# A change to a kernel

A Trainium2 kernel in raw Bass. Each change is traced through the code before it is run; then its result is given, and at the end why.

## The inputs

From the reference program:

~~~python
D_MODEL = 1024
BATCH = 1
SEQ = 256
DEPTH = 1
DEC_BATCH = 8
DEC_SEQ = 16
PAST_LEN = 128
CHUNK = 64
ATT_HEADS = 16
ATT_HEAD_DIM = 64
ATT_KV_HEADS = 4
ATT_WIDTH = ATT_HEADS * ATT_HEAD_DIM
KV_WIDTH = ATT_KV_HEADS * ATT_HEAD_DIM
IDX_HEADS = 4
IDX_DIM = 64
TOPK_MAX = 256
Q_BLOCK = 128
ROPE_THETA = 500000.0
ROPE_FRACTION = 4
SSM_D_INNER = 2 * D_MODEL
SSM_HEAD_DIM = 64
SSM_HEADS = SSM_D_INNER // SSM_HEAD_DIM
SSM_GROUPS = 4
SSM_D_STATE = 128
CONV_WIDTH = 4
CONV_DIM = SSM_D_INNER + 2 * SSM_GROUPS * SSM_D_STATE
N_BRANCHES = 2
IN_SPLITS = (ATT_WIDTH, KV_WIDTH, KV_WIDTH, IDX_HEADS * IDX_DIM, IDX_DIM, IDX_HEADS,
             SSM_D_INNER, CONV_DIM, SSM_HEADS, N_BRANCHES * D_MODEL)
IN_DIM = sum(IN_SPLITS)
PEER_HEADS = 8
PEER_NKEYS = 128
PEER_EXPERTS = PEER_NKEYS * PEER_NKEYS
PEER_QDIM = 256
PEER_TOPK = 16
PEER_BLOCK = 256
DN_ALPHA = (2.0 * DEPTH) ** 0.25
DN_BETA = (8.0 * DEPTH) ** -0.25
LN_EPS = 1e-5
RMS_EPS = 1e-5
NEG_INF = -1e30
~~~

The reference program's inputs, by name, type and shape:

~~~text
x_prompt: float32 [1, 256, 1024]
x_sample: float32 [8, 16, 1024]
cache_k: float32 [1, 8, 128, 4, 64]
cache_v: float32 [1, 8, 128, 4, 64]
cache_kidx: float32 [1, 8, 128, 64]
state_conv: float32 [1, 8, 3, 3072]
state_ssm: float32 [1, 8, 32, 64, 128]
w_in: float32 [1, 1024, 9060]
b_gate: float32 [1, 2048]
conv_w: float32 [1, 4, 3072]
conv_b: float32 [1, 3072]
dt_bias: float32 [1, 32]
a_log: float32 [1, 32]
d_skip: float32 [1, 32]
ssm_norm_w: float32 [1, 2048]
w_attn_br: float32 [1, 1024, 1024]
w_ssm_br: float32 [1, 2048, 1024]
w_out: float32 [1, 1024, 1024]
ln1_g: float32 [1, 1024]
ln1_b: float32 [1, 1024]
peer_wq: float32 [1, 1024, 2048]
peer_keys1: float32 [1, 128, 128]
peer_keys2: float32 [1, 128, 128]
peer_u: float32 [1, 16384, 1024]
peer_v: float32 [1, 16384, 1024]
ln2_g: float32 [1, 1024]
ln2_b: float32 [1, 1024]
~~~

## The kernel

This version passes the check below. Parts that the changes do not touch are left out, as marked.

~~~python
from contextlib import ExitStack, contextmanager
import numpy as np
import concourse.bass as bass
from concourse import mybir
from concourse.alu_op_type import AluOpType as ALU
ACT = mybir.ActivationFunctionType
F32 = mybir.dt.float32
U32 = mybir.dt.uint32
AX_X = mybir.AxisListType.X
ds = bass.ds
P = 128
D = 1024
KC = D // P
TILES = 3
TOK = TILES * P
SEQ, DEC_B, DEC_S, PAST = 256, 8, 16, 128
HEADS, HD, KVH, REP = 16, 64, 4, 4
# ... lines 18 to 20 left out
DI, SH, G, N = 2048, 32, 4, 128
CONV, CW = 3072, 4
CC = CONV // P
PH, NK, PTOP = 8, 128, 16
# ... lines 25 to 28 left out
LOG_SCALE = HD ** -0.5
# ... lines 30 to 33 left out
O_GATE = O_DT + SH
SEG = DEC_S + CW - 1
ROWS = DEC_B * (CW - 1) + CW + 1
VR, SR = 4, 2
WB = 2
RING = 3
SLOTS = RING * WB
# ... lines 41 to 53 stand in the diff
    t = np.arange(P)
    parts = {}
    parts["ident"] = np.eye(P)
    stream = t // DEC_S
# ... lines 58 to 77 left out
    half = rd // 2
    inv = np.float32(500000.0) ** (-(np.arange(half, dtype=np.float32) * np.float32(2)) / np.float32(rd))
    pos = np.stack([t, P + t, PAST + t % DEC_S], 1).astype(np.float32)
# ... lines 81 to 85 left out
    at, cols = 0, []
# ... lines 87 to 93 left out
class Steps:
    def __init__(self, tick, limit, places):
        self.tick, self.limit, self.places, self.n, self.seen = tick, limit, places, 0, []
    def run(self, times):
        for _ in range(times):
# ... lines 99 to 101 left out
    def at(self, place):
        share = self.places(place)
        self.run(share[self.seen.count(place) % len(share)])
        self.seen.append(place)
# ... lines 106 to 109 left out
class Count:
    def __init__(self, sem, start=0, step=1):
        self.sem, self.n, self.step = sem, start, step
# ... lines 113 to 116 left out
    def take(self, eng):
        self.n += 1
        eng.wait_ge(self.sem, self.n * self.step)
    def upto(self, eng):
        eng.wait_ge(self.sem, self.n * self.step)
class Own:
    def __init__(self, eng, sem):
        self.eng, self.step = eng, Count(sem)
        self.last = self.step
    def __call__(self, ins, signal=None):
        self.last = self.step if signal is None else signal
# ... lines 128 to 132 left out
        self.n, self.t, self.streams, self.first = n, TILE[n], TILE[n] == 2, n == 0
# ... lines 134 to 136 left out
def build(nc, a, out, where):
    ctx = ExitStack()
    with ctx:
# ... lines 140 to 144 left out
        def const(name):
            at, shape = where[name]
# ... lines 147 to 150 left out
        ident, tri, same, adm, nadm, id64 = (const(k) for k in ("ident", "tri", "same", "adm", "nadm", "id64"))
        blk, par, parcol, pair, cos, sin, iota = (const(k) for k in ("blk", "par", "parcol", "pair", "cos", "sin", "iota"))
# ... lines 153 to 155 left out
        headp = sb("headp", 3 * SH)
# ... lines 157 to 163 left out
        def take(words):
            v = BIG[:, big[0]:big[0] + words]
            big[0] += words
            return v
        xT = take(KC * P).rearrange("p (k t) -> p k t", k=KC)
        C, YD, B, Z, GX, W = take(CC * P), take(3584), take(2048), take(2048), take(2048), take(4864)
# ... lines 170 to 177 left out
        gate = take(TILES * P)
# ... lines 179 to 183 left out
        xc = C.rearrange("p (c t) -> p c t", c=CC)
        yTv = C[:, 0:2048].rearrange("p (k t) -> p k t", k=16)
        sc, cand = C[:, 0:2048], C[:, 2048:3072]
        ya, attnT, xbt = YD[:, 0:D], YD[:, D:2 * D].rearrange("p (k t) -> p k t", k=KC), YD[:, D:D + 2560]
        tails, qp = YD[:, 0:3072], YD[:, 0:2048]
        qkv = y = B
        x2, ln2 = B[:, D:2 * D], B.rearrange("p (a n) -> p a n", a=2)
        qT = Z.rearrange("p (c t) -> p c t", c=16)
        x1 = GX[:, 0:D]
# ... lines 193 to 199 stand in the diff
            big[0] = zone
            if q.streams:
                q.xraw2 = take(CC * q.raw)
                big[0] = zone
                q.kT = take(5 * P).rearrange("p (v t) -> p v t", v=5)
                q.own = slice(0, P)
                q.kcT = take(5 * 512).rearrange("p (v j s) -> p v j s", v=5, j=4)
            else:
                q.xraw2 = take(CC * q.raw)
                big[0] = zone
                q.kT, q.own = carried_k, slice(q.t * P, q.t * P + P)
            q.xraw = q.xraw2.rearrange("p (c t) -> p c t", c=CC)
            q.qn = take(512).rearrange("p (r t) -> p r t", r=REP)
# ... lines 213 to 219 stand in the diff
            q.PT = take(1024).rearrange("p (h r t) -> p h r t", h=2, r=REP)
            if q.streams:
                q.qm = take(512).rearrange("p (r t) -> p r t", r=REP)
                q.tail = take(CC * q.nrow).rearrange("p (c j) -> p c j", c=CC)
                far = [take(D) for _ in range(2)]
# ... lines 225 to 227 left out
                q.rtmp = [take(160) for _ in range(4)]
            else:
                assert big[0] <= LAY
                q.rtmp = [W[:, 3200 + 160 * i:3360 + 160 * i] for i in range(4)]
            big[0] = zone
            q.xdt = [take(512) for _ in range(2)]
            q.xdtd = [take(512) for _ in range(2)]
# ... lines 235 to 260 left out
        ts16 = tiny(128).rearrange("p (h k) -> p h k", h=PH)
        pos, phi = tiny(128, U32), tiny(128, U32)
        phf, e1, e2 = tiny(128), tiny(128), tiny(128)
        room[0] = [small[:, :], 0]
        s8 = tiny(8)
        dtr, dtv, dta, dtu, dtw, av = (tiny(SH) for _ in range(6))
        acs, ex = tiny(2 * SH), tiny(3 * SH)
        negA = tiny(SH)
# ... lines 269 to 282 left out
        conv_done, silu_done, tails_ready = sem("conv_done"), sem("silu_done"), sem("tails_ready")
        rope_done, cache_in = sem("rope_done"), sem("cache_in")
# ... lines 285 to 287 left out
        dt_e, dt_v = sem("dt_steps_by_act"), sem("dt_steps_by_dve")
        a_ready, sum_ready, ex_ready = sem("a_ready"), sem("sums_ready"), sem("decays_ready")
        gates_ready = sem("gates_ready")
# ... lines 291 to 299 left out
        keys_in, score_e, score_v = sem("keys_in"), sem("ts_shifted"), sem("ts_exp")
        idx_ready = sem("idx_ready")
# ... lines 302 to 306 left out
        before, nv, ns = {}, 0, 0
        for q in passes:
# ... lines 309 to 311 left out
            for name, v, w in [("x", 0, 2), ("conv", 0, CONVS), ("rows", 3 * q.first, 0), ("dt", 0, 1), ("qkv", 0, 4),
# ... lines 313 to 317 left out
                nv, ns = nv + v, ns + w
# ... lines 319 to 322 left out
        def _(sp):
            def load_x(q, dst, done):
                src = a["x_sample"].rearrange("b s n -> (b s) n") if q.streams else a["x_prompt"][0][q.t * P:(q.t + 1) * P]
                sp.dma_start(dst, src).then_inc(done, 16)
# ... lines 327 to 331 left out
            def load(source, released):
                for h in range(2):
                    b = count[0] % 4
                    count[0] += 1
                    if free[b] is not None:
                        sp.wait_ge(*free[b])
                    sp.dma_start(wbuf[b], source[:, HALF * h:HALF * h + HALF, :]).then_inc(w_in_sem[b], 16)
# ... lines 339 to 345 left out
            def old_state(c):
                sp.dma_start(passes[0].sst[c % STATES], old[c]).then_inc(old_in[c % STATES], 16)
            def store_new_rows(q):
                t = q.t
                if t != 0:
                    sp.wait_ge(sb_drained, SR + before[q.n, "attention"][1])
                    dst = out["s_conv"][0].rearrange("b j n -> (b j) n") if t == 2 else out["p_conv"][0, 0]
                    sp.dma_start(dst, tails[0:q.nrow, :]).then_inc(tails_out[q.n], 16)
                sp.wait_ge(rope_done, q.n + 1)
                for name, o, n in (("k", O_K, 256), ("v", O_V, 256), ("kidx", O_KI, 64)):
# ... lines 356 to 361 left out
                    sp.dma_start(dst, qkv[:, o:o + n]).then_inc(kv_out[q.n], 16)
            sp.dma_start(ident, a["table"][:, 0:P]).then_inc(const_in, 16)
            load_x(passes[0], x1, x_in[0])
            for q in passes:
                n = q.n
                at = {name: before[n, name] for name in ("conv", "qkv", "z", "ya", "ym", "out", "wq")}
                for i in range(CONVS):
                    load(wtile(w_in, O_XBC + 512 * i), (sb_filled, at["conv"][1] + i + 1))
                    if q.first and i == 1:
                        sp.dma_start(rowsin[0:24, :], a["state_conv"][0].rearrange("b j n -> (b j) n")).then_inc(rows_in, 16)
                        sp.dma_start(rowsin[24:28, :], a["conv_w"][0]).then_inc(rows_in, 16)
                        sp.dma_start(rowsin[28:29, :], a["conv_b"]).then_inc(rows_in, 16)
                        sp.dma_start(normin[0:16, :], a["ssm_norm_w"][0].rearrange("(c p) -> c p", p=P)).then_inc(rows_in, 16)
                    if q.first and i == 4:
                        sp.dma_start(cst[:, P:], a["table"][:, P:]).then_inc(const_in, 16)
# ... lines 377 to 387 stand in the diff
                    sp.dma_start(q.keys2[:, 1, :], a["peer_keys2"][0]).then_inc(keys_in, 16)
                for j in range(8):
                    if q.first and j == 2:
# ... lines 391 to 393 left out
                    load(wtile(w_in, O_Z + 512 * j if j < 4 else O_GATE + 512 * (j - 4)),
                         (fill_done, j + 1) if q.first else (sb_filled, at["z"][1] + j + 1))
                for b in range(2):
                    load(wtile(a["w_attn_br"][0], 512 * b), (vb_filled, at["ya"][0] + b + 1))
                if not q.first:
                    store_new_rows(q)
                for i in range(2):
# ... lines 401 to 405 left out
                    if q.first:
                        sp.wait_ge(vb_filled, before[n, "ssd"][0])
                        for c in range(SOON, STATES):
                            old_state(c)
                        for c in range(16):
                            sp.wait_ge(new_ready, 2 * (c + 1))
                            sp.dma_start(new[c], q.sst[c % STATES]).then_inc(new_out[c % STATES], 16)
                            if 1 <= c and c - 1 + STATES < 16:
                                k = (c - 1) % STATES
                                sp.wait_ge(new_out[k], 16 * ((c - 1) // STATES + 1))
                                old_state(c - 1 + STATES)
                        for k in range(STATES):
                            sp.wait_ge(new_out[k], 16 * (16 // STATES))
                    if q.t == 1:
                        sp.wait_ge(sb_drained, SR + before[n, "yT"][1])
                        sp.dma_start(out["p_ssm"][0, 0].rearrange("(c h) q n -> (h q) c n", h=2),
                                     pso.rearrange("p (c n) -> p c n", c=16)).then_inc(pso_out, 16)
                    sp.wait_ge(y_done, n + 1)
                    for k, name in enumerate(("ln1_g", "ln1_b")):
                        sp.dma_start(ln1[:, k, :], a[name][0].partition_broadcast(P)).then_inc(ln1_in[n], 16)
                    sp.wait_ge(sb_filled, before[n, "ym"][1])
# ... lines 427 to 429 left out
                if n + 1 < TILES:
                    sp.wait_ge(mixed_ready, 2 * (n + 1))
# ... lines 432 to 434 left out
            sp.wait_ge(h_ready, TILES)
            for i, name in enumerate(("ln2_g", "ln2_b")):
                sp.dma_start(ln2[:, i, :], a[name][0].partition_broadcast(P)).then_inc(ln2_in, 16)
            for n, t in enumerate(TILE):
                dst = out["y_sample"].rearrange("b s n -> (b s) n") if t == 2 else out["y_prompt"][0][t * P:(t + 1) * P]
                sp.wait_ge(y_out_ready, n + 1)
                sp.dma_start(dst, yout[n]).then_inc(y_out, 16)
            sp.wait_ge(pso_out, 16)
            for q in passes:
                sp.wait_ge(kv_out[q.n], 16 * 3)
                if q.t:
                    sp.wait_ge(tails_out[q.n], 16)
            sp.wait_ge(y_out, 16 * TILES)
        @block.gpsimd
        def _(pool):
            for i, name in enumerate(("dt_bias", "a_log", "d_skip")):
                pool.dma_start(headp[:, i * SH:(i + 1) * SH], a[name][0].partition_broadcast(P)).then_inc(par_in, 16)
            pool.dma_start(wdt, a["w_in"][0][:, O_DT:O_DT + SH].rearrange("(k p) n -> p k n", p=P)).then_inc(wdt_in, 16)
            table_u, table_v = a["peer_u"][0], a["peer_v"][0]
            def gather(table, slot, col, done):
# ... lines 455 to 462 stand in the diff
                        k = b % RING * WB + j
                        gather(table_u, uslot[k], WB * b + j, u_in[k])
                c = b - 2
# ... lines 466 to 472 left out
        def _(pe):
            vf, vd = Count(vb_filled), Count(vb_drained)
            sf, sd = Count(sb_filled), Count(sb_drained)
            loaded = [Count(s, step=16) for s in w_in_sem]
            tile_at = [0]
            mm = nc.tensor.matmul
# ... lines 479 to 495 left out
            def tick(k):
# ... lines 497 to 499 left out
                if b % BLOCKS == 0:
                    if b == 0:
                        pe.wait_ge(fill_kept, FILLS)
                    else:
                        pe.wait_ge(acc_read, b // BLOCKS)
# ... lines 505 to 510 left out
            steps = Steps(tick, 0, tick_places)
# ... lines 512 to 548 left out
            def turn(dst, src, ids):
                return nc.tensor.transpose(dst, src, ids)
# ... lines 551 to 574 left out
            def mixer(q):
# ... lines 576 to 616 left out
                if t != 0:
                    if q.streams:
                        pe.wait_ge(tails_ready, 1)
                    for c in range(6):
                        dst = sbank()
                        for i in range(4):
                            src = q.tail[:, 4 * c + i, :] if q.streams else q.xraw[:, 4 * c + i, P:P + 3]
                            last = turn(dst[0:q.nrow, i * P:(i + 1) * P], src, ident)
# ... lines 625 to 628 left out
                dst = sbank()
                for v in range(KVH):
                    last = mm(dst[0:64, v * P:(v + 1) * P], qkv[:, O_K + v * HD:O_K + (v + 1) * HD], ident, start=True, stop=True)
                sf.give(last)
# ... lines 633 to 643 stand in the diff
                def turn_q(o):
                    dst = vbank()
                    for r in range(REP):
                        for half in range(2 if q.streams else 1):
                            last = mm(dst[64 * half:64 * half + 64, r * P:(r + 1) * P],
                                      qkv[:, o + r * HD:o + (r + 1) * HD], ident, start=True, stop=True)
                    vf.give(last)
                def dot_keys(v):
                    for pr in range(2):
                        dst = vbank()
                        for r in (2 * pr, 2 * pr + 1):
                            o = (r % 2) * 256
                            if t < 2:
                                last = mm(dst[:, o:o + q.keys], q.qn[0:64, r, :], q.kT[0:64, v, 0:q.keys], start=True, stop=True)
# ... lines 658 to 721 left out
                pe.wait_ge(silu_done, q.n + 1)
# ... lines 723 to 738 left out
                def decays(g):
                    dst = vbank()
                    vf.give(mm(dst[:, 0:P], xc[:, 16 + g, :], xc[:, 20 + g, :], start=True, stop=True))
                    for half in range(2):
                        dst = vbank()
                        for i in range(4):
                            hh = g * 8 + half * 4 + i
# ... lines 746 to 830 left out
                def scores(quarters, ring, bank):
# ... lines 832 to 835 left out
                    for quarter in quarters:
                        dst = bank()
                        for i in range(4):
                            last = mm(dst[:, i * P:(i + 1) * P], qT[:, 4 * quarter + i, :], keysT[:, i % 2, :],
                                      start=True, stop=True)
                        ring.give(last)
                phase("wq")
                for j in range(2):
                    product(xT, sf, sbank)
# ... lines 845 to 863 stand in the diff
            steps.limit = TICKS
            for _ in range(LATE):
                steps.at("last")
            places.append(steps.seen)
            steps.run(TICKS)
        @block.scalar
        def _(act):
            sf, sd = Count(sb_filled), Count(sb_drained, start=SR)
# ... lines 872 to 876 left out
            def f(o, i, func=ACT.Copy, **kw):
                return nc.scalar.activation(o, i, func, **kw)
# ... lines 879 to 882 left out
            def tick(k):
                if 1 <= k <= TOTAL:
# ... lines 885 to 887 left out
                    for j in range(WB):
                        last = f(diag[:, (k - 1) % DIAGS * WB + j, :], id64, scale=w8[(k - 1) % 2][:, j:j + 1])
# ... lines 890 to 895 left out
            steps = Steps(tick, 0, tick_places)
            def kept(j):
                return (Z if j < 4 else GX)[:, j % 4 * 512:j % 4 * 512 + 512]
            def fill(k):
                k -= 1
                if 0 <= k < FILLS:
# ... lines 902 to 910 stand in the diff
                sd.give(f(xT[:, 4 * half:4 * half + 4, :], src[:, :].rearrange("p (k s) -> p k s", k=4)))
            def conv_tile(q, i):
                src, c = bank(), slice(4 * i, 4 * i + 4)
                if q.streams:
                    for k in range(4):
                        last = f(q.xraw[:, 4 * i + k, :].rearrange("p (b s) -> p b s", b=DEC_B)[:, :, 3:SEG],
                                 src[:, k * P:(k + 1) * P].rearrange("p (b s) -> p b s", b=DEC_B))
                    sd.give(last)
                else:
                    sd.give(f(q.xraw[:, c, 3:3 + P], src[:, :].rearrange("p (c t) -> p c t", c=4)))
            def mixer(q):
                t = q.t
                step = fills.at if q.first else steps.at
                if q.first:
                    for half in range(2):
                        keep_T(half)
                    for i in range(EARLY):
# ... lines 928 to 933 stand in the diff
                for j in range(4):
# ... lines 935 to 959 stand in the diff
                    for c in range(6):
                        src = bank()
                        sd.give(f(tails[0:q.nrow, c * 512:(c + 1) * 512], src[0:q.nrow, :]))
                step("tails")
                src = bank()
                sd.give(f(q.kT[0:64, 0:4, q.own], src[0:64, :].rearrange("p (v s) -> p v s", v=4)))
                src = bank()
                sd.give(f(q.kT[0:64, 4, q.own], src[0:64, 0:P]))
                if q.streams:
                    for v in range(5):
                        src = bank()
                        sd.give(f(q.kcT[:, v, :, :], src[:, :].rearrange("p (j s) -> p j s", j=4)))
                step("keys")
                def exps(v):
                    n = q.n * KVH + v
# ... lines 975 to 1014 left out
                f(ex[:, 2 * SH:3 * SH], ex[:, 2 * SH:3 * SH], ACT.Exp).then_inc(ex_ready, 1)
# ... lines 1016 to 1023 left out
                for g in range(G):
                    act.wait_ge(seg_ready, q.n * G + g + 1)
                    f(q.MT[g % 2], q.MT[g % 2], ACT.Exp).then_inc(seg_exp, 1)
# ... lines 1027 to 1039 left out
                f(rstd[:, 0:G], ms[:, 0:G], ACT.Sqrt, scale=1.0 / 512, bias=eps).then_inc(rms_root, 1)
# ... lines 1041 to 1057 left out
                step("hT")
                if q.first:
                    src = bank()
                    sd.give(f(keysT, src[:, 0:256].rearrange("p (a n) -> p a n", a=2)))
                def keep_qT(quarters):
                    for quarter in quarters:
                        src = bank()
                        sd.give(f(qT[:, 4 * quarter:4 * quarter + 4, :], src[:, :].rearrange("p (c s) -> p c s", c=4)))
                def keep_qp(j):
                    src = bank()
                    sd.give(f(qp[:, j * 512:(j + 1) * 512], src[:, :]))
                act.wait_ge(h_ready, q.n + 1)
                for j in range(2):
                    keep_qp(j)
# ... lines 1072 to 1086 stand in the diff
                for i in range(3):
# ... lines 1088 to 1102 stand in the diff
            root(2, 1, var2_ready, root2_ready)
        @block.vector
        def _(dve):
            own = Own(dve, dve_step)
# ... lines 1107 to 1114 left out
            def bc(ap, shape):
                return ap.to_broadcast([P] + list(shape))
# ... lines 1117 to 1144 left out
            def tick(k):
# ... lines 1146 to 1148 left out
                if 1 <= k <= TOTAL:
                    dve.wait_ge(gelu_done, k)
                    at = (k - 1) * WB
                    tt(w8[(k - 1) % 2], gl[(k - 1) % 2], gate[:, at:at + WB], ALU.mult).then_inc(w_ready, 1)
# ... lines 1153 to 1160 left out
            steps = Steps(tick, 0, tick_places)
# ... lines 1162 to 1168 left out
            def mixer(q):
                t = q.t
                step = fills.at if q.first else steps.at
                if q.first:
# ... lines 1173 to 1175 left out
                    src = bank()
                    own(cp(normT[:, :], src[:, 0:16]), vd)
                    own.settle()
                    own(cp(q.xraw.rearrange("p c (b s) -> p c b s", b=DEC_B)[:, :, :, 0:3],
# ... lines 1180 to 1186 stand in the diff
                        own(cp(q.xraw[:, :, 0:3], carried_raw))
                own.settle()
                arrived = Count(sb_drained, start=SR + before[q.n, "conv"][1])
                for c in range(CC):
                    if c % 4 == 0:
                        arrived.take(dve)
                    if q.streams:
                        row = q.xraw[:, c, :].rearrange("p (b s) -> p b s", b=DEC_B)
                        fir([row[:, :, k:k + DEC_S] for k in range(CW)], xc[:, c, :].rearrange("p (b s) -> p b s", b=DEC_B),
                            rowsT[:, c, :]).then_inc(conv_done, 1)
                    else:
                        row = q.xraw[:, c, :]
                        fir([row[:, k:k + P] for k in range(CW)], xc[:, c, :], rowsT[:, c, :]).then_inc(conv_done, 1)
                        if c % 6 == 5:
                            step("z")
                if q.streams:
                    cp(q.tail.rearrange("p c (b j) -> p c b j", b=DEC_B),
                       q.xraw.rearrange("p c (b s) -> p c b s", b=DEC_B)[:, :, :, DEC_S:SEG]).then_inc(tails_ready, 1)
# ... lines 1205 to 1209 left out
                def rope(o, heads):
                    v = qkv[:, o:o + heads * HD].rearrange("p (h n) -> p h n", h=heads)
                    T = [x[:, 0:heads * 8].rearrange("p (h n) -> p h n", h=heads) for x in q.rtmp]
                    c, s = bc(cos[:, t, :].unsqueeze(1), [heads, 8]), bc(sin[:, t, :].unsqueeze(1), [heads, 8])
# ... lines 1214 to 1218 left out
                    own(tt(v[:, :, 0:8], T[0], T[1], ALU.subtract))
                    own(tt(v[:, :, 8:16], T[2], T[3], ALU.add))
                    own.settle()
                rope(0, HEADS + KVH)
                rope(O_QI, IH + 1)
                dve.sem_inc(rope_done, 1)
                if t == 0:
                    own(cp(carried_v, qkv[:, O_V:O_V + 256]))
                if q.first:
# ... lines 1228 to 1236 stand in the diff
                own(tsc(dta, dtr, -1.0, None, ALU.mult))
                own.settle()
                tt(dta, dta, dtr, ALU.max).then_inc(dt_v, 1)
                dve.wait_ge(dt_e, 2 * q.n + 1)
                tsc(dtw, dtu, 1.0, None, ALU.add).then_inc(dt_v, 1)
                own(tsc(dtv, dtu, 1.0, -1.0, ALU.add, ALU.add))
                dve.wait_ge(dt_e, 2 * q.n + 2)
                own.settle()
                own(tsc(dta, dtv, 0.0, None, ALU.is_equal))
                own.settle()
                own(tt(dtv, dtv, dta, ALU.add))
                own(tt(dtw, dtw, dta, ALU.add))
# ... lines 1249 to 1251 left out
                own(tt(dtw, dtw, dtu, ALU.mult))
                own.settle()
                own(tt(dtv, dtv, dtw, ALU.mult))
                own.settle()
                own(stt(dtv, dtr, 0.0, dtv, ALU.max, ALU.add))
                if q.first:
# ... lines 1258 to 1263 stand in the diff
                    src = bank()
                    v = src[:, :].rearrange("p (r s) -> p r s", r=REP)
                    if t < 2:
                        vd.give(cp(q.qn[0:64, :, :], v[0:64]))
                    else:
                        cp(q.qn[0:64, :, :], v[0:64])
                        vd.give(tt(q.qm, v, bc(pair.unsqueeze(1), [REP, P]), ALU.mult))
                S = q.keys
                def index_scores():
                    s, tmp = q.score[:, 0:S], q.scoret[:, 0:S]
                    for pr in range(2):
                        src = bank()
                        for r in range(2):
                            hh = 2 * pr + r
                            wi = qkv[:, O_WI + hh:O_WI + hh + 1]
# ... lines 1279 to 1306 left out
                def logits(v):
# ... lines 1308 to 1311 left out
                    for pr in range(2):
                        src = bank()
                        own(tt(lm[:, 2 * pr:2 * pr + 2, 0:S], src[:, :].rearrange("p (r s) -> p r s", r=2)[:, :, 0:S],
                               bc(q.negm[:, 0:S].unsqueeze(1), [2, S]), ALU.add), vd)
# ... lines 1316 to 1320 left out
                def normalise(v):
                    n = q.n * KVH + v
                    o = 4 * (n % 2)
                    dve.wait_ge(exp_done, n + 1)
                    own(nc.vector.reciprocal(rec[:, o:o + 4], sums[:, o:o + 4]))
                    own.settle()
# ... lines 1327 to 1333 stand in the diff
                        index_scores()
                        select()
                    else:
# ... lines 1337 to 1340 left out
                    step("item2")
                    if v < KVH:
                        normalise(v)
                    step("item3")
                dve.wait_ge(gates_ready, q.n + 1)
# ... lines 1346 to 1353 left out
                tt(ex[:, 2 * SH:3 * SH], acs[:, SH:2 * SH], acs[:, 0:SH], ALU.subtract).then_inc(sum_ready, 1)
# ... lines 1355 to 1359 left out
                def decays(g):
                    k, hs = g % 2, slice(g * 8, g * 8 + 8)
# ... lines 1362 to 1365 left out
                    for half in range(2):
                        src = bank()
                        for i in range(4):
                            hh = g * 8 + half * 4 + i
# ... lines 1370 to 1380 left out
                for g in range(G):
# ... lines 1382 to 1384 left out
                    tt(MT, MT, bc(cbm.unsqueeze(1), [8, P]), ALU.mult).then_inc(mt_ready, 1)
# ... lines 1386 to 1401 left out
                    hs = slice(g * 8, g * 8 + 8)
# ... lines 1403 to 1436 left out
                tt(y4, y4, bc(rstd[:, 0:G].unsqueeze(2), [G, 512]), ALU.mult).then_inc(yn_ready, 1)
                step("yT")
                for i in range(2):
# ... lines 1440 to 1444 left out
                    tt(ya[:, c], ya[:, c], g1, ALU.add).then_inc(mixed_ready, 1)
                    step("ym")
                step("mixedT")
                dve.wait_ge(x2_in[q.n], 16)
                dve.wait_ge(ln1_in[q.n], 32)
                for b in range(2):
                    src = bank()
                    c = slice(b * 512, (b + 1) * 512)
# ... lines 1453 to 1456 left out
                step("hT")
                for _ in range(2):
                    step("wq")
                for quarter in range(2):
# ... lines 1461 to 1467 stand in the diff
                        own(nc.vector.max(val[:, at], s))
                    own.settle()
                    for s, val, idx in rows:
                        own(nc.vector.max_index(idx[:, at], val[:, at], s))
                    own.settle()
                    if at.start == 0:
# ... lines 1474 to 1527 stand in the diff
            fills = Steps(lambda k: None, 0, fill_places)
            for q in passes:
                steps.limit = q.n * BLOCKS
# ... lines 1531 to 1537 stand in the diff
            last_norm(2)
        assert places[0] == places[1] == places[2], "ticks out of step"
_INS = ['x_prompt', 'x_sample', 'cache_k', 'cache_v', 'cache_kidx', 'state_conv', 'state_ssm', 'w_in', 'b_gate', 'conv_w',
        'conv_b', 'dt_bias', 'a_log', 'd_skip', 'ssm_norm_w', 'w_attn_br', 'w_ssm_br', 'w_out', 'ln1_g', 'ln1_b',
        'peer_wq', 'peer_keys1', 'peer_keys2', 'peer_u', 'peer_v', 'ln2_g', 'ln2_b']
_OUTS = [("y_prompt", (1, SEQ, D)), ("y_sample", (DEC_B, DEC_S, D)), ("p_k", (1, 1, SEQ, KVH, HD)), ("p_v", (1, 1, SEQ, KVH, HD)),
         ("p_kidx", (1, 1, SEQ, HD)), ("p_conv", (1, 1, CW - 1, CONV)), ("p_ssm", (1, 1, SH, HD, N)),
         ("s_k", (1, DEC_B, DEC_S, KVH, HD)), ("s_v", (1, DEC_B, DEC_S, KVH, HD)), ("s_kidx", (1, DEC_B, DEC_S, HD)),
         ("s_conv", (1, DEC_B, CW - 1, CONV)), ("s_ssm", (1, DEC_B, SH, HD, N))]
# ... lines 1547 to 1562 left out
~~~

## The check

Each version is built for the chip and then run in the instruction-level simulator with its race detector on. The run must end, and the outputs must be finite and agree with the reference within bounds. A version can fail by a data race, a semaphore race, a deadlock, NaN or inf, wrong values, a read of memory that it has not written, or a refusal by the build. The simulator fills memory that was never written with NaN and refuses most reads of bytes that still belong to an earlier tile. The race detector takes semaphore waits and drains, with what follows from them, as order. Queue order serves between TensorE's matmuls and transposes, except in the row-tile case below; on another engine it does not order a compute instruction's write after an earlier compute instruction's read, whatever the distance. It also counts as data races, when nothing orders them, two engines on one PSUM bank and 32-partition quadrant, reads included; two matmuls from different row tiles of one tiling mode into one bank and quadrant; and two Pool instructions in which different Q7 cores both read or both write the same 16 partitions, the cores being counted from each operand's start partition. A wait on an engine's compute instruction covers its earlier compute instructions. Most reads of SBUF or PSUM bytes last written under another tensor's name are refused, padding included.

## Change 1, to the kernel above

~~~diff
--- before.py
+++ after.py
@@ -41,13 +41,15 @@
 BLOCKS = PH * PTOP // WB
 TOTAL = TILES * BLOCKS
 TICKS = TOTAL + 2
+PARTS = 4
+PART = BLOCKS // PARTS
 DIAGS = 4
 EARLY, CONVS, HALF = 2, CC // 4, KC // 2
 LATE = 8
 STATES, SOON = 8, 6
 FILLS = 8
 FILL_AT = dict(dt=(2,), keys=(1,), item1=(1,), item2=(1, 0))
-TICKS_AT = dict(dt=(0,), z=(2,), gates=(2,), item2=(0,), item3=(0,), ya=(2,), y=(0,), yT=(2,), ym=(2,), mixedT=(2,), out=(2,), hT=(2,), wq=(2,), last=(2,))
+TICKS_AT = dict(dt=(0,), z=(1, 0), gates=(1, 0), xbt=(2,), y=(2, 1), late=(2, 1), last=(2,))
 LN2_AT = {2 * BLOCKS + 12: 0, 2 * BLOCKS + 24: 1}
 TILE = (2, 0, 1)
 def const_table():
@@ -193,7 +195,7 @@
         yout = [GX[:, 0:D], GX[:, D:2 * D], Z[:, 0:D]]
         pso = W[:, 0:2048]
         ln1 = W[:, 2560:4608].rearrange("p (a n) -> p a n", a=2)
-        hot = W[:, 3200:4224].rearrange("p (k j) -> p k j", j=PTOP)
+        hot = W[:, 3200:3712].rearrange("p (k j) -> p k j", j=PTOP)
         rowsin, normin = YD[:, 0:3072], YD[:, 3072:3072 + P]
         def lay(q):
             zone = LAY if q.streams else LAY - 4864
@@ -213,7 +215,8 @@
             q.score, q.negm, q.scoret = take(256), take(256), take(256)
             if q.streams:
                 big[0] = zone + 4672
-                q.kc = take(5 * 512).rearrange("p (v n) -> p v n", v=5)
+                q.kc = take(2048).rearrange("p (b n) -> p b n", b=DEC_B)
+                q.kic = take(512).rearrange("p (b n) -> p b n", b=DEC_B)
                 q.vc = take(2048).rearrange("p (b n) -> p b n", b=DEC_B)
             spot = big[0]
             q.lm = [take(1024).rearrange("p (r s) -> p r s", r=REP) for _ in range(2)]
@@ -377,11 +380,8 @@
                 for j in range(4):
                     load(wtile(w_in, 512 * j), (sb_filled, at["qkv"][1] + j + 1))
                 if q.first:
-                    for v in range(KVH):
-                        sp.dma_start(q.kc[:, v, :].rearrange("p (b n) -> p b n", b=DEC_B),
-                                     a["cache_k"][0][:, :, v, :].rearrange("b s n -> s b n")).then_inc(cache_in, 16)
-                    sp.dma_start(q.kc[:, 4, :].rearrange("p (b n) -> p b n", b=DEC_B),
-                                 a["cache_kidx"][0].rearrange("b s n -> s b n")).then_inc(cache_in, 16)
+                    sp.dma_start(q.kc, a["cache_k"][0].rearrange("b s v n -> s b (v n)")).then_inc(cache_in, 16)
+                    sp.dma_start(q.kic, a["cache_kidx"][0].rearrange("b s n -> s b n")).then_inc(cache_in, 16)
                     sp.dma_start(q.vc, a["cache_v"][0].rearrange("b s v n -> s b (v n)")).then_inc(cache_in, 16)
                     sp.dma_start(bgrow[0:4, :], a["b_gate"][0].rearrange("(r n) -> r n", n=512)).then_inc(bg_in, 16)
                     sp.dma_start(q.keys2[:, 0, :], a["peer_keys1"][0]).then_inc(keys_in, 16)
@@ -455,8 +455,8 @@
                 pool.indirect_dma_start(slot, None, table, bass.IndirectOffsetOnAxis(ap=eidx[:, col:col + 1], axis=0)).then_inc(done, 16)
             for b in range(TICKS):
                 if b < TOTAL:
-                    if b % (BLOCKS // 2) == 0:
-                        pool.wait_ge(idx_ready, b // (BLOCKS // 2) + 1)
+                    if b % PART == 0:
+                        pool.wait_ge(idx_ready, b // PART + 1)
                     for j in range(WB):
                         if b >= RING:
                             pool.wait_ge(dot_done, WB * (b - RING) + j + 1)
@@ -633,11 +633,12 @@
                 dst = sbank()
                 sf.give(mm(dst[0:64, 0:P], qkv[:, O_KI:O_KI + HD], ident, start=True, stop=True))
                 if q.streams:
-                    pe.wait_ge(cache_in, 16 * 6)
+                    pe.wait_ge(cache_in, 16 * 3)
                     for v in range(5):
                         dst = sbank()
                         for j in range(4):
-                            last = turn(dst[:, j * P:(j + 1) * P], q.kc[:, v, j * P:(j + 1) * P], ident)
+                            src = q.kic[:, 2 * j:2 * j + 2, :] if v == KVH else q.kc[:, 2 * j:2 * j + 2, v * HD:(v + 1) * HD]
+                            last = turn(dst[:, j * P:(j + 1) * P], src, ident)
                         sf.give(last)
                 s_written()
                 step("keys")
@@ -845,19 +846,20 @@
                     step("wq")
                 scores((0, 1), vf, vbank)
                 for j in range(2):
-                    step("late")
+                    steps.at("late")
                     product(xT, sf, sbank)
-                step("late")
+                steps.at("late")
                 scores((2, 3), sf, sbank)
                 phase("end")
-                step("late")
-                step("late")
+                steps.at("late")
+                steps.limit = q.n * BLOCKS + PART
+                steps.at("late")
                 if q.n + 1 < TILES:
                     x_to_T(passes[q.n + 1])
                 for i in range(3):
                     if q.n + 1 < TILES and i < EARLY:
                         conv_tile(i)
-                    step("late")
+                    steps.at("late")
             for q in passes:
                 steps.limit = q.n * BLOCKS
                 mixer(q)
@@ -902,9 +904,9 @@
                     act.wait_ge(fill_done, k + 1)
                     f(kept(k), psum[6 + k % 2][:, :]).then_inc(fill_kept, 1)
             fills = Steps(fill, FILLS + 1, fill_places)
-            def exp_scores(n, half):
-                act.wait_ge(score_e, 2 * n + half + 1)
-                v = ts16[:, 4 * half:4 * half + 4, :]
+            def exp_scores(n, part):
+                act.wait_ge(score_e, PARTS * n + part + 1)
+                v = ts16[:, 2 * part:2 * part + 2, :]
                 f(v, v, ACT.Exp).then_inc(score_v, 1)
             def keep_T(half):
                 src = bank()
@@ -928,6 +930,8 @@
                         conv_tile(q, i)
                 for i in range(EARLY, CONVS):
                     conv_tile(q, i)
+                    if i == CONVS - 1 and not q.first:
+                        exp_scores(q.n - 1, 2)
                     step("conv")
                 src = bank()
                 sd.give(f(dtr, src[:, 0:SH]))
@@ -935,25 +939,29 @@
                     src = bank()
                     sd.give(f(qkv[:, j * 512:(j + 1) * 512], src[:, :]))
                     if j == 3 and not q.first:
-                        exp_scores(q.n - 1, 1)
+                        exp_scores(q.n - 1, 3)
                     step("qkv")
-                if not q.first:
+                def time_steps():
+                    act.wait_ge(dt_v, 2 * q.n + 1)
+                    if q.first:
+                        f(negA, headp[:, SH:2 * SH], ACT.Exp)
+                    f(dtu, dta, ACT.Exp, scale=-1.0).then_inc(dt_e, 1)
+                    act.wait_ge(dt_v, 2 * q.n + 2)
+                    f(dtw, dtw, ACT.Ln).then_inc(dt_e, 1)
+                    act.wait_ge(conv_done, CC * (q.n + 1))
+                    f(C, C, ACT.Silu).then_inc(silu_done, 1)
+                def glu():
+                    f(Z, Z, ACT.Silu)
+                    f(GX, GX, ACT.Sigmoid).then_inc(gates_ready, 1)
+                if q.first:
+                    time_steps()
+                else:
                     for j in range(8):
                         src = bank()
                         sd.give(f(kept(j), src[:, :]))
+                        if j == 5:
+                            time_steps()
                         step("z" if j < 4 else "gates")
-                act.wait_ge(dt_v, 2 * q.n + 1)
-                if q.first:
-                    f(negA, headp[:, SH:2 * SH], ACT.Exp)
-                f(dtu, dta, ACT.Exp, scale=-1.0).then_inc(dt_e, 1)
-                act.wait_ge(dt_v, 2 * q.n + 2)
-                f(dtw, dtw, ACT.Ln).then_inc(dt_e, 1)
-                def glu():
-                    f(Z, Z, ACT.Silu)
-                    f(GX, GX, ACT.Sigmoid).then_inc(gates_ready, 1)
-                act.wait_ge(conv_done, CC * (q.n + 1))
-                f(C, C, ACT.Silu).then_inc(silu_done, 1)
-                if not q.first:
                     glu()
                 step("dt")
                 if t != 0:
@@ -1072,15 +1080,17 @@
                     step("wq")
                 keep_qT((0, 1))
                 for j in range(2, 4):
-                    step("late")
+                    steps.at("late")
                     keep_qp(j)
-                step("late")
+                steps.at("late")
                 keep_qT((2, 3))
                 for quarter in (2, 3):
                     src = bank()
                     sd.give(f(sc[:, quarter * 512:(quarter + 1) * 512], src[:, :]))
-                step("late")
-                step("late")
+                exp_scores(q.n, 0)
+                steps.at("late")
+                steps.limit = q.n * BLOCKS + PART
+                steps.at("late")
                 if q.n + 1 < TILES:
                     for half in range(2):
                         keep_T(half)
@@ -1088,15 +1098,15 @@
                     if q.n + 1 < TILES and i < EARLY:
                         conv_tile(passes[q.n + 1], i)
                     if i == 2:
-                        exp_scores(q.n, 0)
-                    step("late")
+                        exp_scores(q.n, 1)
+                    steps.at("late")
             for q in passes:
                 steps.limit = q.n * BLOCKS
                 mixer(q)
             steps.limit = TICKS
             for i in range(LATE):
-                if i == LATE - 1:
-                    exp_scores(2, 1)
+                if i in (LATE // 2 - 1, LATE - 1):
+                    exp_scores(2, 2 + i // (LATE // 2))
                 steps.at("last")
             places.append(list(steps.seen))
             steps.run(TICKS)
@@ -1180,7 +1190,8 @@
                            rowsT[:, :, 0:24].rearrange("p c (b j) -> p c b j", b=DEC_B)))
                 else:
                     dve.wait_ge(sb_drained, SR + before[q.n - 1, "end"][1])
-                    pick(q.n - 1, 1, lambda place: step("conv" if place < CONVS - EARLY else "qkv"))
+                    pick(q.n - 1, 2, lambda: step("conv"))
+                    pick(q.n - 1, 3, lambda: step("qkv"))
                     if t == 0:
                         own(nc.vector.memset(q.xraw[:, :, 0:3], 0.0))
                     else:
@@ -1228,9 +1239,7 @@
                     for _ in range(4):
                         step("qkv")
                 else:
-                    for _ in range(4):
-                        step("gates")
-                step("dt")
+                    step("gates")
                 dve.wait_ge(par_in, 48)
                 own(tt(dtr, dtr, headp[:, 0:SH], ALU.add))
                 own.settle()
@@ -1258,6 +1267,10 @@
                     own(tsc(negA, negA, -1.0, None, ALU.mult))
                 own.settle()
                 tt(av, dtv, negA, ALU.mult).then_inc(a_ready, 1)
+                if not q.first:
+                    for _ in range(3):
+                        step("gates")
+                step("dt")
                 step("tails")
                 step("keys")
                 def keep_q():
@@ -1327,7 +1340,7 @@
                     lm = q.lm[n % 2]
                     tt(lm[:, :, 0:S], lm[:, :, 0:S], bc(rec[:, o:o + 4].unsqueeze(2), [REP, S]), ALU.mult).then_inc(probs_ready, 1)
                 if q.streams:
-                    dve.wait_ge(cache_in, 16 * 6)
+                    dve.wait_ge(cache_in, 16 * 3)
                 keep_q()
                 for m, v in enumerate(items):
                     if v == KVH:
@@ -1461,7 +1474,9 @@
                     src = bank()
                     own(cp(sc[:, quarter * 512:(quarter + 1) * 512], src[:, :]), vd)
                 own.settle()
-                pick(q.n, 0, lambda place: step("late"))
+                pick(q.n, 0, lambda: steps.at("late"))
+                steps.limit = q.n * BLOCKS + PART
+                pick(q.n, 1, lambda: steps.at("late"))
             def best_of_two(rows):
                 for at in (slice(0, 8), slice(8, 16)):
                     for s, val, idx in rows:
@@ -1474,54 +1489,51 @@
                         for s, val, idx in rows:
                             own(nc.vector.match_replace(s, val[:, at], s, GONE))
                         own.settle()
-            def pick(n, half, pause):
-                chunks, heads = range(8 * half, 8 * half + 8), range(4 * half, 4 * half + 4)
-                hs, ns = slice(4 * half, 4 * half + 4), slice(64 * half, 64 * half + 64)
+            def pick(n, part, pause):
+                chunks, heads = range(4 * part, 4 * part + 4), range(2 * part, 2 * part + 2)
+                hs, ns = slice(2 * part, 2 * part + 2), slice(32 * part, 32 * part + 32)
                 for c in chunks[::2]:
                     best_of_two([(sc[:, x * NK:(x + 1) * NK], v16[:, x, :], i16[:, x, :]) for x in (c, c + 1)])
-                    pause(c % 8 // 2)
+                    pause()
                 own(cp(f16[:, chunks[0]:chunks[-1] + 1, :], i16[:, chunks[0]:chunks[-1] + 1, :]))
                 v4 = v16.rearrange("p (h a) k -> p h a k", a=2)
                 for hh in heads:
-                    own(tt(cand[:, hh % 4 * 256:(hh % 4 + 1) * 256].rearrange("p (i j) -> p i j", i=PTOP),
+                    own(tt(cand[:, hh % 2 * 256:(hh % 2 + 1) * 256].rearrange("p (i j) -> p i j", i=PTOP),
                            bc(v4[:, hh, 0, :].unsqueeze(2), [PTOP, PTOP]), bc(v4[:, hh, 1, :].unsqueeze(1), [PTOP, PTOP]),
                            ALU.add))
                 own.settle()
-                for hh in heads[::2]:
-                    best_of_two([(cand[:, x % 4 * 256:(x % 4 + 1) * 256], ts16[:, x, :], pos[:, x * PTOP:(x + 1) * PTOP])
-                                 for x in (hh, hh + 1)])
-                    pause(4 + hh % 4 // 2)
+                best_of_two([(cand[:, x % 2 * 256:(x % 2 + 1) * 256], ts16[:, x, :], pos[:, x * PTOP:(x + 1) * PTOP])
+                             for x in heads])
+                pause()
                 f4 = f16.rearrange("p (h a) k -> p h a k", a=2)
                 for a_half, (op, by, e) in enumerate(((ALU.logical_shift_right, 4, e1), (ALU.bitwise_and, 15, e2))):
                     own(tsc(phi[:, ns], pos[:, ns], by, None, op))
                     own.settle()
                     own(cp(phf[:, ns], phi[:, ns]))
                     own.settle()
-                    own(tt(hot, bc(phf[:, ns].unsqueeze(2), [64, PTOP]), bc(iota.unsqueeze(1), [64, PTOP]), ALU.is_equal))
+                    own(tt(hot, bc(phf[:, ns].unsqueeze(2), [32, PTOP]), bc(iota.unsqueeze(1), [32, PTOP]), ALU.is_equal))
                     own.settle()
                     for hh in heads:
-                        hv = hot[:, hh % 4 * PTOP:(hh % 4 + 1) * PTOP, :]
+                        hv = hot[:, hh % 2 * PTOP:(hh % 2 + 1) * PTOP, :]
                         own(tt(hv, hv, bc(f4[:, hh, a_half, :].unsqueeze(1), [PTOP, PTOP]), ALU.mult))
                     own.settle()
                     own(nc.vector.tensor_reduce(e[:, ns], hot, AX_X, ALU.add))
                     own.settle()
-                    if a_half == 0:
-                        pause(6)
-                at = slice(n * P + 64 * half, n * P + 64 * half + 64)
+                at = slice(n * P + 32 * part, n * P + 32 * part + 32)
                 own(stt(eidx[:, at], e1[:, ns], float(NK), e2[:, ns], ALU.mult, ALU.add))
                 own(cp(s8[:, hs], ts16[:, hs, 0]))
                 own.settle()
                 dve.sem_inc(idx_ready, 1)
-                own(tt(ts16[:, hs, :], ts16[:, hs, :], bc(s8[:, hs].unsqueeze(2), [4, PTOP]), ALU.subtract))
+                own(tt(ts16[:, hs, :], ts16[:, hs, :], bc(s8[:, hs].unsqueeze(2), [2, PTOP]), ALU.subtract))
                 own.settle()
                 dve.sem_inc(score_e, 1)
-                pause(7)
-                dve.wait_ge(score_v, 2 * n + half + 1)
+                pause()
+                dve.wait_ge(score_v, PARTS * n + part + 1)
                 own(nc.vector.tensor_reduce(s8[:, hs], ts16[:, hs, :], AX_X, ALU.add))
                 own.settle()
                 own(nc.vector.reciprocal(s8[:, hs], s8[:, hs]))
                 own.settle()
-                own(tt(gate[:, at].rearrange("p (h k) -> p h k", h=4), ts16[:, hs, :], bc(s8[:, hs].unsqueeze(2), [4, PTOP]),
+                own(tt(gate[:, at].rearrange("p (h k) -> p h k", h=2), ts16[:, hs, :], bc(s8[:, hs].unsqueeze(2), [2, PTOP]),
                        ALU.mult))
                 own.settle()
             own(nc.vector.memset(zero, 0.0))
@@ -1531,7 +1543,8 @@
                 mixer(q)
             steps.limit = TICKS
             dve.wait_ge(sb_drained, SR + before[2, "end"][1])
-            pick(2, 1, lambda place: steps.at("last"))
+            for part in (2, 3):
+                pick(2, part, lambda: steps.at("last"))
             places.append(list(steps.seen))
             steps.run(TICKS)
             add_experts(2)
~~~

### Trace

1. Hunks in order.
 - Constants: `PARTS = 4`, `PART = BLOCKS // PARTS` = 16, and a new `TICKS_AT` table.
 - `hot`: 1024 words become 512, at W[3200:3712].
 - `q.kc` (5*512) becomes `q.kc` (2048) plus `q.kic` (512).
 - SP: five key-cache DMAs become two, on `cache_in`.
 - Pool: `idx_ready` gate every 16 blocks.
 - PE: `cache_in` threshold and the cache transposes' sources.
 - PE, ACT, DVE tails: `steps.at("late")`, with the limit raised by PART.
 - ACT: `exp_scores` by part; `time_steps` moved into the z/gates loop.
 - DVE: `gates` steps moved around the dt arithmetic; `pick` by quarter.

2. Space. Old `kc` was 2560 words; new is 2048 + 512 = 2560, so `q.vc` starts where it did. `hot` shrinks inside its old range. `q.xraw2` for a prompt tile starts at W[0] (zone is LAY - 4864, the length of W). If the raw width is 131, it ends at 24*131 = 3144, below 3200. No growth.

3. `cache_in`. Three DMAs now (`q.kc`, `q.kic`, `q.vc`), each +16, give 48. Both printed waits are `16 * 3`, the full total, so no partial count can satisfy them.

4. Cache transposes: is the column order kept? Old row v held (b n), and columns j*128.. were batches 2j, 2j+1 with 64 values each. New `q.kc[:, 2 * j:2 * j + 2, v * HD:(v + 1) * HD]` walks two batches at stride 256, then 64 values: same order. For v = 4, `q.kic[:, 2*j:2*j+2, :]` is 128 contiguous words. j = 3 reaches batch 7, in range. The operand is now [128, 2, 64] where it was two-dimensional. Partition step is still dim 0, and later dims are element steps, which the Trainium skill's SBUF page states is the operand form. fp32 dtype and 128 columns are unchanged. Whether the `transpose` builder insists on a 2-D input is not printed; this stays a small risk.

5. `pick` indices. Part 0: chunks 0..3, heads 0,1, ns 0:32. Part 1: chunks 4..7, heads 2,3, ns 32:64. Part 3: chunks 12..15, heads 6,7, ns 96:128. Chunk pair (2h, 2h+1) belongs to head h, so each part has its own pairs. `cand` uses `hh % 2`: 512 of its 1024 words. `hot` is [32,16], matching `[32, PTOP]`, with slices 0:16 and 16:32. `s8[:, hs]` has 2 columns, matching `[2, PTOP]`. The gate slice of 32 splits as h=2 by 16. Shapes agree.

6. Score data. Part 0 and 1 need `sc` columns 0:1024, which the DVE copies itself and settles (`for quarter in range(2)`). Parts 2 and 3 need ACT's quarters 2,3; the DVE waits `SR + before[q.n - 1, "end"][1]` before them, and `SR + before[2, "end"][1]` in the tail. While the DVE picks 0 and 1, ACT writes only columns 1024:2048, and `cand` starts at 2048. No overlap.

7. Reuse of `cand`, `hot`, `s8` between parts is on one engine, so queue order does not suffice for write after read. `best_of_two` ends with `own.settle()`, the reduction of `hot` is settled, and the last gate product is settled. Each reuse follows a wait.

8. Semaphores. `idx_ready` rises once per part: 12 in all; Pool at b = 0 waits 1, b = 16 waits 2, b = 176 waits 12. Columns: blocks 16p..16p+15 use eidx columns 32p..32p+31, exactly what part p wrote. `score_e` and `score_v` use 4n + part + 1 on both sides; ACT calls parts 0,1 in the tail, 2 at i = 5 and 3 at j = 3 of the next pass, and in the end at i = 3 (`2 + 0`) and i = 7 (`2 + 1`). Twelve matching pairs, in order.

9. Step counts across engines. PE late: 2 + 1 + 1 before the limit, 1 + 3 after. ACT: 2 + 1 + 1, then 1 + 3. DVE: each `pick` pauses 2 (chunks) + 1 + 1 = 4, with the limit between the picks. All 4|4. "conv" and "qkv" get 4 pauses each from parts 2 and 3; ACT has 4 of each. "last" gets 8, equal to LATE. The order assertion holds for printed places.

10. Could `exp_scores` cross with a tick? DVE raises `score_e` before its fourth pause and waits `score_v` after it. ACT runs `exp_scores(q.n, 0)` before its fourth late, and `exp_scores(q.n, 1)` at i == 2 before its eighth. So ACT never needs the fourth pause to end first, and a DVE tick waiting `gelu_done` finds ACT free to run its tick. No cycle.

11. Limits. Raised to n*64 + 16 only after `pick(q.n, 0)` returns, gates settled. Tick 15 needs u block 15 and v block 13, and Pool issues v 13 at b = 15, before it stops for part 1. The next pass sets (n+1)*64, and "conv" and "qkv" are in neither table, but the DVE picks parts 2 and 3 before its z steps. The table lookup itself is left out.

12. Ticks inside pass 0. Tick 2 on PE waits `fill_kept` at FILLS = 8; fills are placed at dt, keys, item1 and item2, well before late. Pool already gathered after the first pick, so the slots were in use there before. Other tick scratch is unprinted.

13. `LN2_AT` at tick 140 writes `yout` in GX or Z. In pass 2 the limit is 144. After the raise at most 2+1+2+1 = 6 ticks run, from at most 128 to 134, so 140 is not met inside the mixer. In "last", eight ticks during part 2 reach 142 and sixteen reach 150, below 160 where part 2's gates start. Tick 140 falls at the earliest in the pause after `score_e`.

14. `time_steps` order. ACT: z×4, gates, then at j = 5 drain and `time_steps`, then three gates, `glu`, dt. DVE: z×4 in the fir loop, one gates, dt arithmetic through `a_ready`, three gates, dt. ACT's waits on `dt_v` 2n+1 and 2n+2 meet DVE increments issued before DVE's second gates; DVE's `dt_e` waits meet increments from `time_steps`. `conv_done` precedes both. The bank of j = 5 is already drained, so PE is not held by it. In the first pass `time_steps` runs before dt, and DVE's fills are empty lambdas.

15. Silu on C moves before the drains of gates 6 and 7. It waits `CC * (q.n + 1)`, and C has no other writer there; `kept` writes Z and GX. PE still waits `silu_done`.

16. Weighing. No fault is established. Remaining doubts are the three-dimensional transpose source and the changed tick places (xbt, y, late) whose scratch is unprinted. The riskiest new access is the cache transpose, closed by `pe.wait_ge(cache_in, 16 * 3)` and the equal column order. The forecast is a pass.

Verdict before the run: it passes the check (chance of passing: 77 in 100).

### Result

The version was refused by the build.

~~~text
AssertionError: matmul: the stationary operand (lhsT) lowers to [[39880, 128], [256, 2], [1, 64]], which must be a [K, M] pattern with exactly one free dimension (got 3 dims including the partition dim); slice or rearrange lhsT so its free dims merge (the compiler back end: "RHS AP can only have one free dimension")
  line 472, in build: @block.tensor
  line 865, in _: mixer(q)
  line 641, in mixer: last = turn(dst[:, j * P:(j + 1) * P], src, ident)
  line 550, in turn: return nc.tensor.transpose(dst, src, ids)
~~~

## Trying a fix

Step 4 of the trace left this open as a small risk; the message settles it. The build refuses the transpose at line 641 because its source becomes the stationary operand, and that must have one free dimension. The pattern [[39880, 128], [256, 2], [1, 64]] is 128 partitions, two batches at step 256 and 64 values. The change's new source, `q.kc[:, 2 * j:2 * j + 2, v * HD:(v + 1) * HD]`, brings it about: each batch row now holds KVH * HD = 256 words, so the two 64-word runs cannot merge. The `q.kic` branch is contiguous and merges. This repair takes one batch per instruction and puts batch 2j on output partitions 0:64 and batch 2j + 1 on 64:128, as the single transpose did. Splitting here keeps the new cache layout and its two DMAs. `turn_q` already prints such half-height products against `ident`.

~~~diff
--- before.py
+++ after.py
@@ -638,6 +638,7 @@
                         dst = sbank()
                         for j in range(4):
-                            src = q.kic[:, 2 * j:2 * j + 2, :] if v == KVH else q.kc[:, 2 * j:2 * j + 2, v * HD:(v + 1) * HD]
-                            last = turn(dst[:, j * P:(j + 1) * P], src, ident)
+                            for half in range(2):
+                                src = q.kic[:, 2 * j + half, :] if v == KVH else q.kc[:, 2 * j + half, v * HD:(v + 1) * HD]
+                                last = mm(dst[64 * half:64 * half + 64, j * P:(j + 1) * P], src, ident, start=True, stop=True)
                         sf.give(last)
                 s_written()
~~~

Each stationary operand is now 128 partitions by 64 contiguous words, and the two outputs fill the same 128 partitions in the old order. All rows of the array take part, so no row tiles differ, and `sf.give(last)` still counts one bank. Nothing accumulates, so a second `start=True` loses no data. No space or count changes. The remaining risk is a fault the build stop hid, mainly in the changed tick places xbt, y and late with their unprinted scratch. A pass is more likely. Chance of passing: 76 in 100.

The patched version failed with a data race.

~~~text
RaceCondition: Single-core race (core 0)
READ(BIG) without proper synchronization with prior op WRITE(BIG) which is Activation instruction #239, but this READ is only synchronized with Activation instructions through #237.
Prior Instruction I-9427 : ACT Activation wait:S[s_bank_filled]>=115 out=[dt.float32@BIG_set+12800:[[39880, 128], [1, 512]]] in=[dt.float32@bank4_set:[[512, 128], [1, 512]], 0, 1, 0] func=ActivationFunctionType.Copy  update:S[s_bank_drained]++1
Current Instruction I-9437 : ACT Activation out=[dt.float32@BIG_set+11776:[[39880, 128], [1, 2048]]] in=[dt.float32@BIG_set+11776:[[39880, 128], [1, 2048]], 0, 1, 0] func=ActivationFunctionType.Sigmoid  update:S[gates_ready]++1
~~~

### A second try, on top of the first

The first fault is gone: the build passes, and a race that its refusal hid now shows. The Sigmoid in `glu` reads 2048 words from 11776, which is `GX`. The earlier Copy writes 512 words at 12800, 1024 further on, so it is `kept(6)`. ACT is only ordered after its own #237, not #239; queue order does not serve. Before the change the `dt_v` and `conv_done` waits stood after all eight drains, and DVE raised `dt_v` after its `gates` steps, whose ticks wait `gelu_done`, likely raised by ACT after those drains. The change moved `time_steps()` to j == 5, so nothing orders drains 6 and 7 before `glu`. A wait on the drain count before `glu()` supplies it for both and keeps the early `time_steps`. The first pass reaches `glu` elsewhere and keeps its order.

~~~diff
--- before.py
+++ after.py
@@ -964,4 +964,5 @@
                             time_steps()
                         step("z" if j < 4 else "gates")
+                    sd.upto(act)
                     glu()
                 step("dt")
~~~

Each drain raises `sb_drained` through `sd.give`, so `sd.upto(act)` waits for exactly the copies already issued, drains 6 and 7 included. The wait needs no other engine beyond what those copies already needed, so it adds no cycle, and later increments follow it in ACT's program order. It rests on the left-out `give` counting as its uses suggest. A further race from the moved steps or thinner ticks could still be hidden; a pass is somewhat more likely. Chance of passing: 69 in 100.

The patched version passed the check.

The run confirms both patches together: the build accepts the split products, and the race is gone. The patched version was not run on a chip. The wait cures the fault. It holds `glu` until copies 6 and 7 have ended and keeps the early `time_steps()`, the new layout and its DMAs; the split gives up the single transpose per pair of batches. How `give` counts, the tick that raises `gelu_done` and the first pass's call of `glu` are left-out lines that the try guessed at. That drain 7 raced as well is read from the code, not reported.

## Why change 1 failed

The build's message gives the rule for the first fault: lhsT takes exactly one free dimension. The earlier `q.kc[:, v, j * P:(j + 1) * P]` kept it with 128 contiguous words, because one DMA per head had regrouped the cache.

The second fault has the check's rule: on ACT, queue order does not order a read after an earlier write of the same bytes, so the writer's completion must reach the reader through a wait or a drain. Before the change the exchange with DVE came after all the drains and likely carried that order, through ticks whose ACT lines are left out.

On a chip. The build refuses this version, so no program exists and nothing reaches a chip.

The trace in hindsight. Step 4 went wrong. It saw that "The operand is now [128, 2, 64] where it was two-dimensional", then met it with the general SBUF operand form, where later dims are element steps. That form does not speak for the stationary operand's own limit on free dims. Step 16 kept the operand as a doubt, yet closed it with `pe.wait_ge(cache_in, 16 * 3)` and column order, which concern timing and values.

Steps 14 and 15 missed the second fault, which the second run showed. They checked that the moved exchange still met its partners and that C had no other writer, but did not ask what else its waits had ordered. With `time_steps()` at j = 5 they stand before the last two drains. `gates=(1, 0)` places no tick after j = 7, and no later printed wait on ACT stands before `glu()`.

To carry over. When a re-layout makes a matmul's or transpose's stationary operand a slice over two axes, compare the outer step with the inner run length: outside the fp8 DoubleRow modes, unless they merge into one free dimension, the build refuses the operand, however correct its element order. When a change moves a wait earlier, list every read and write that now falls behind it and find what else orders the later accesses that conflict with it, on the same engine too.
